# A change to a kernel

A Trainium2 kernel in raw Bass. Each change is traced through the code before it is run; then its result is given, and at the end why.

## The inputs

From the reference program:

~~~python
D_MODEL = 2048
BATCH = 1
SEQ = 256
DEPTH = 1
SB_HEADS = 4
SB_HEAD_DIM = 256
SB_WIDTH = SB_HEADS * SB_HEAD_DIM
Q_BLOCK = 128
K_BLOCK = 128
GM_GROUPS = 4
GM_CHUNK = 128
GM_WIDTH = 512
GM_GROUP_DIM = GM_WIDTH // GM_GROUPS
S5_WIDTH = 512
S5_GROUP_DIM = 16
S5_GROUPS = S5_WIDTH // S5_GROUP_DIM
S5_STATE = 64
S5_DT_MIN = 1e-3
S5_DT_MAX = 1e-1
N_BRANCH = 3
MEM_LEN = 256
X_HEADS = 4
X_HEAD_DIM = 128
X_WIDTH = X_HEADS * X_HEAD_DIM
FFN_HIDDEN = ((8 * D_MODEL + 3 * 256 - 1) // (3 * 256)) * 256
RMS_EPS = 1e-6
OFF_Q = SB_WIDTH
OFF_K = OFF_Q + SB_WIDTH
OFF_V = OFF_K + SB_WIDTH
OFF_GM = OFF_V + 2 * GM_WIDTH
OFF_S5 = OFF_GM + S5_WIDTH
N_IN = OFF_S5 + N_BRANCH * D_MODEL
kernel_name = "hybrid_sb_gmlp_s5_gated_block"
~~~

The reference program's inputs, by name, type and shape:

~~~text
x: float32 [1, 256, 2048]
mem: float32 [1, 256, 2048]
mix_pre_gain: float32 [1, 2048]
mix_post_gain: float32 [1, 2048]
w_in: float32 [1, 2048, 10752]
gm_v_gain: float32 [1, 512]
gm_w_s: float32 [1, 4, 128, 128]
gm_b_s: float32 [1, 4, 128]
s5_lam_re: float32 [1, 32, 64]
s5_lam_im: float32 [1, 32, 64]
s5_log_dt: float32 [1, 32]
s5_b_re: float32 [1, 32, 64, 16]
s5_b_im: float32 [1, 32, 64, 16]
s5_c_re: float32 [1, 32, 16, 64]
s5_c_im: float32 [1, 32, 16, 64]
s5_d: float32 [1, 512]
s5_w_glu: float32 [1, 512, 1024]
w_br_a: float32 [1, 1024, 2048]
w_br_b: float32 [1, 512, 2048]
w_br_c: float32 [1, 512, 2048]
w_out: float32 [1, 2048, 2048]
xattn_pre_gain: float32 [1, 2048]
xattn_post_gain: float32 [1, 2048]
mem_gain: float32 [1, 2048]
w_xq: float32 [1, 2048, 512]
w_xkv: float32 [1, 2048, 1024]
w_xo: float32 [1, 512, 2048]
ffn_pre_gain: float32 [1, 2048]
ffn_post_gain: float32 [1, 2048]
w_ffn_in: float32 [1, 2048, 11264]
w_ffn_out: float32 [1, 5632, 2048]
~~~

## The kernel

This version passes the check below. Parts that the changes do not touch are left out, as marked.

~~~python
from contextlib import ExitStack
import math
import concourse.bass as bass
from concourse import mybir
F32 = mybir.dt.float32
F32R = mybir.dt.float32r
ACT = mybir.ActivationFunctionType
ALU = mybir.AluOpType
AX = mybir.AxisListType
P = 128
HALVES = 2
SEQ = P * HALVES
D = 2048
NC = 512
KT = D // P
UK = 2
RING = 4
CU = KT // UK
HEADS, HDIM = 4, 256
GROUPS, GCHUNK = 4, 128
S5_PAIRS, S5_TILES = 16, 4
STATE, GCH = 64, 16
XHEADS, XDIM = 4, 128
FFN = 5632
OFF_GATES = 3072 + 1024 + 512
OFF_S5 = 3072 + 1024
EPS = 1e-6
U_S5, U_PRE, U_PROJ, U_MID, U_GLU, U_GATE = 0, 8, 24, 88, 104, 108
U_BR, U_OUT, U_MK, U_XQ, U_MV = 172, 204, 236, 244, 252
U_XO, U_FI, U_FO, U_END = 260, 268, 444, 532
G_S5, G_PRE, G_PROJ, G_MID, G_GLU, G_GATE, G_BR, G_OUT, G_MK, G_XQ, G_MV, G_XO, G_FI, G_FO = (
    0, 1, 3, 11, 13, 15, 23, 35, 39, 40, 41, 42, 46, 68)
T_X, T_GLU, T_BR, T_MEM, T_X1, T_X2, T_FFN = 0, 8, 10, 18, 26, 34, 42
N_X, N_GM, N_Y1, N_MEM, N_X1, N_Y2, N_X2, N_Y3 = range(8)
C_MIX, C_XAT, C_MEM, C_FFN, C_LRE, C_LIM, C_LDT, C_D, C_BS, C_END = 0, 16, 32, 48, 64, 80, 96, 112, 116, 120
# ... lines 36 to 43 left out
        self.engine, self.sem, self.count, self.offset = engine, sem, 0, 0
# ... lines 45 to 54 left out
def trunk(nc, x, mem, mix_pre_gain, mix_post_gain, w_in, gm_v_gain, gm_w_s, gm_b_s,
# ... lines 56 to 58 left out
    with ExitStack() as ctx:
# ... lines 60 to 65 left out
        def sem(name):
            return ctx.enter_context(nc.semaphore(name))
# ... lines 68 to 70 left out
        xT_hi = at("xT_hi", 48, [KT, SEQ], F32R)
        xT_lo = at("xT_lo", 64, [KT, SEQ], F32R)
# ... lines 73 to 76 left out
        ycT_hi = at("ycT_hi", 96, [4, SEQ], F32R)
        ycT_lo = at("ycT_lo", 100, [4, SEQ], F32R)
        gT_hi = at("gT_hi", 112, [4, SEQ], F32R)
        gT_lo = at("gT_lo", 116, [4, SEQ], F32R)
# ... lines 81 to 83 left out
        yc = at("yc", 128, [HALVES, NC])
        gates = at("gates", 132, [12, HALVES, NC])
# ... lines 86 to 96 left out
        rows = at("rows", 192, [P])
# ... lines 98 to 109 left out
        sig_g = at("sig_g", 132, [HALVES, NC])
# ... lines 111 to 124 left out
        xres = at("xres", 180, [HALVES, D])
        mg = at("mg", 196, [HALVES, NC])
        mt = at("mt", 200, [NC])
        mT_hi = at("mT_hi", 80, [KT, SEQ], F32R)
        mT_lo = at("mT_lo", 96, [KT, SEQ], F32R)
        mq = at("mq", 112, [HALVES, NC])
        yg = at("yg", 116, [HALVES, D])
        post_gain = at("post_gain", 132, [D])
        k_tok = at("k_tok", 140, [HALVES, XHEADS, XDIM])
        v_tok = at("v_tok", 144, [HALVES, XHEADS, XDIM])
        q_tok = at("q_tok", 148, [HALVES, XHEADS, XDIM])
        kxT = at("kxT", 152, [XHEADS, SEQ])
        qxT = at("qxT", 156, [XHEADS, SEQ])
        prob = at("prob", 160, [XHEADS, HALVES, SEQ])
        pT = at("pT", 168, [XHEADS, 2, SEQ])
        oT_hi = at("oT_hi", 176, [XHEADS, SEQ], F32R)
        oT_lo = at("oT_lo", 196, [XHEADS, SEQ], F32R)
        xsm = at("xsm", 200, [4, XHEADS * HALVES])
        hT_hi = at("hT_hi", 80, [FFN // P, SEQ], F32R)
        hT_lo = at("hT_lo", 124, [FFN // P, SEQ], F32R)
        silu_g = at("silu_g", 168, [HALVES, NC])
        hb = at("hb", 172, [HALVES, NC])
        yg3 = at("yg3", 48, [HALVES, D])
        post_gain3 = at("post_gain3", 64, [D])
        junk = at("junk", 202.5, [NC])
        ident = at("ident", 204.5, [P])
# ... lines 151 to 157 left out
        rstd = at("rstd", 207.6875, [8, HALVES])
        halfpi = at("halfpi", 207.75, [1])
        scrap = at("scrap", 207.78125, [4])
        acc = ps("acc", [P, HALVES, NC])
# ... lines 162 to 168 stand in the diff
        acc_taken = [sem("acc0_taken"), sem("acc1_taken")]
        turned, turn_hi, turn_lo = sem("turned"), sem("turn_hi"), sem("turn_lo")
        inv_ready, rstd_ready = sem("inv_ready"), sem("rstd_ready")
        act_own, dve_own, pool_own = sem("act_own"), sem("dve_own"), sem("pool_own")
        x_landed = [sem(f"x_landed{i}") for i in range(4)]
        gain_row_landed, rows_landed, ldt_spread = sem("gain_row_landed"), sem("rows_landed"), sem("ldt_spread")
# ... lines 175 to 181 left out
        s5_x, s5_y, s5_ysb, s5_gelu, gT_hi_ready, gT_ready = (
# ... lines 183 to 190 left out
        ws_landed, ws_turned, wsT_ready, mixed_done, yb_ready, yb_turned, yb_hi, yb_lo = (
            sem("ws_landed"), sem("ws_turned"), sem("wsT_ready"), sem("mixed_done"), sem("yb_ready"),
            sem("yb_turned"), sem("yb_hi"), sem("yb_lo"))
        mg_ready, xres_landed, gain_landed, mq_landed, mq_squared = (
            sem("mg_ready"), sem("xres_landed"), sem("gain_landed"), sem("mq_landed"), sem("mq_squared"))
        squared, x1_ready, x2_ready = sem("squared"), sem("x1_ready"), sem("x2_ready")
        k_turned, kx_ready, q_turned, qx_ready = sem("k_turned"), sem("kx_ready"), sem("q_turned"), sem("qx_ready")
        xz_done, xmax_ready, xexp_done, xp_ready, p_turned, pT_ready, xo_done, xo_hi, xo_lo = (
            sem("xz_done"), sem("xmax_ready"), sem("xexp_done"), sem("xp_ready"), sem("p_turned"),
            sem("pT_ready"), sem("xo_done"), sem("xo_hi"), sem("xo_lo"))
        silu_ready, hb_ready, out_ready, out_landed = (
            sem("silu_ready"), sem("hb_ready"), sem("out_ready"), sem("out_landed"))
        block = ctx.enter_context(nc.Block())
        def kview(w):
            return w.rearrange("(k p) n -> p k n", p=P)
        w_in_k, w_glu_k, wa_k, wb_k, wc_k = (kview(w[0]) for w in (w_in, s5_w_glu, w_br_a, w_br_b, w_br_c))
        w_out_k, w_xq_k, w_xkv_k, w_xo_k = (kview(w[0]) for w in (w_out, w_xq, w_xkv, w_xo))
        w_fi_k, w_fo_k = kview(w_ffn_in[0]), kview(w_ffn_out[0])
# ... lines 209 to 212 left out
        def _(sp_):
# ... lines 214 to 217 left out
            def load_chunk(u, j0, w, col, units, k0=0):
                for j in range(units):
                    load(u + j0 + j, (j0 + j) % RING,
                         w[:, k0 + UK * j:k0 + UK * (j + 1), bass.ds(col, NC)])
            def load_x(n):
                sp_.dma_start(x_tok[:, :, n * NC:(n + 1) * NC], x_v[:, :, n * NC:(n + 1) * NC]).then_inc(x_landed[n], 16)
            load_x(0)
            load_chunk(U_S5, 0, w_in_k, OFF_S5, 1)
            load_x(1)
            load_chunk(U_S5, 1, w_in_k, OFF_S5, 1, UK)
# ... lines 228 to 234 stand in the diff
                for c in range(2):
                    load_chunk(i * 16 + U_PROJ, CU * c, w_in_k, i * (2 * NC) + c * NC, CU)
            for c in range(2):
# ... lines 238 to 254 left out
            with sp_.Fori(0, 11) as i:
                load_chunk(i * 16 + U_FI, 0, w_fi_k, i * NC, CU)
                load_chunk(i * 16 + U_FI, CU, w_fi_k, i * NC + FFN, CU)
            with sp_.Fori(0, 2) as i:
                for c in range(2):
                    load_chunk(i * 44 + U_FO, 22 * c, w_fo_k, i * (2 * NC) + c * NC, 22)
            for n in range(4):
                sp_.wait_ge(out_ready, n + 1)
                sp_.dma_start(out_v[:, :, n * NC:(n + 1) * NC], xres[:, :, n * NC:(n + 1) * NC]).then_inc(out_landed, 16)
            sp_.wait_ge(out_landed, 64)
        @block.gpsimd
        def _(pool):
            own = Chain(pool, pool_own)
# ... lines 268 to 295 left out
            for k in range(7):
                L = 1 << k
# ... lines 298 to 346 left out
            g.dma_start(post_gain[:], mix_post_gain[0:1].to_broadcast([P, D])).then_inc(gain_landed, 16)
# ... lines 348 to 350 left out
            for h in range(HALVES):
                pool.wait_ge(acc_taken[h], G_OUT + 4)
            g.dma_start(post_gain[:], xattn_post_gain[0:1].to_broadcast([P, D])).then_inc(gain_landed, 16)
            pool.wait_ge(unit_used, U_FO)
            g.dma_start(post_gain3[:], ffn_post_gain[0:1].to_broadcast([P, D])).then_inc(gain_landed, 16)
        @block.scalar
        def _(act):
            own = Chain(act, act_own)
            a_ = nc.scalar
            def r_of(n, h):
                return rstd[:, n, h:h + 1]
            def split(ub, qb, j):
# ... lines 363 to 365 left out
                act.wait_ge(w_landed[j % RING], (qb + j // RING + 1) * 16)
                if not isinstance(u, int) or u >= RING:
                    act.wait_ge(unit_used, u - (RING - 1))
                a_.activation(w_hi[:, j % RING], raw[:, j % RING], ACT.Copy).then_inc(hi_ready, 1)
            def wait_acc(h, g, u_last):
                if h == 0:
# ... lines 372 to 381 stand in the diff
                    a_.activation(d, src, func, scale=r_of(norm, h) if norm is not None else 1.0).then_inc(acc_taken[h], 1)
            def square(g, u_last, n, col, before, b=0):
                for h in range(HALVES):
                    wait_acc(h, g, u_last)
                    a_.activation(junk[:], bank(b, h), ACT.Square,
                                  accum_out=ss[:, n % 4, h, bass.ds(col, 1)]).then_inc(squared, 1)
# ... lines 388 to 393 left out
            def turn_hi_parts(t, dst, k0, gain=None):
                for b in range(2):
                    act.wait_ge(turned, t + b + 1)
                    if gain is None:
                        last = a_.activation(dst[:, bass.ds(k0 + 2 * b, 2)].rearrange("p k t -> p (k t)"), tr[:, b], ACT.Copy)
                    else:
                        for k in range(2):
                            last = a_.activation(dst[:, bass.ds(k0 + (2 * b + k), 1)].rearrange("p k t -> p (k t)"),
                                                 tr[:, b, k * SEQ:(k + 1) * SEQ], ACT.Copy,
                                                 scale=cols[:, bass.ds(k0 + (gain + 2 * b + k), 1)])
                    last.then_inc(turn_hi, 1)
            def root(n, k):
                act.wait_ge(inv_ready, k + 1)
                a_.activation(rstd[:, n], inv[:, n], ACT.Sqrt).then_inc(rstd_ready, 1)
# ... lines 408 to 421 stand in the diff
            a_.activation(cols[:, 0:KT], side[:, 0, 0:KT], ACT.Copy).then_inc(cols_ready, 1)
            act.wait_ge(cols_ready, 1)
            turn_hi_parts(T_X, xT_hi, 0, C_MIX)
# ... lines 425 to 429 left out
            for j in range(CU):
# ... lines 431 to 442 left out
                if j == 5:
# ... lines 444 to 447 left out
                    a_.activation(sinA[:], ang[:], ACT.Sin).then_inc(prm_sin, 1)
                if j == 6:
                    root(N_X, 0)
                if j == 7:
                    act.wait_ge(rstd_ready, 1)
# ... lines 453 to 467 stand in the diff
                    if j == 0:
                        act.wait_ge(s5_turned, i + 1)
                        a_.activation(uB[:].rearrange("p a b -> p (a b)"), side[:, 0], ACT.Copy).then_inc(s5_uB, 1)
# ... lines 471 to 480 left out
            def gelu_step(j):
# ... lines 482 to 490 left out
                if j == 3:
                    root(N_GM, 1)
            gate_chunks(U_MID, U_MID // RING, G_MID, 10, 2, gelu_step)
            for j in range(4):
# ... lines 495 to 501 stand in the diff
                own.enter(i, 0, 2)
                def head_step(j):
                    if j == 1:
                        act.wait_ge(qk_turned, i + 1)
                        a_.activation(qT[:].rearrange("p a b -> p (a b)"), side[:, 0], ACT.Copy).then_inc(qT_ready, 1)
# ... lines 507 to 513 left out
                    if j == 10:
                        act.wait_ge(yb_turned, i + 1)
                        a_.activation(ybT_hi[:, bass.ds(i, 1)].rearrange("p k t -> p (k t)"), side[:, 1, SEQ:], ACT.Copy).then_inc(yb_hi, 1)
                    if j == 9:
                        act.wait_ge(lw_ready, i + 1)
                        a_.activation(wz[:], zm[:], ACT.Exp).then_inc(w_exp, 1)
                    if j == 13:
                        act.wait_ge(ya_done, i + 1)
# ... lines 522 to 533 stand in the diff
                branches(i, True)
            preload(1, ACT.Sqrt)
# ... lines 536 to 559 left out
            for j in range(CU):
                if j < 4:
                    square_quarter(N_X1, j, 10 + 2 * j)
                if j == 2:
                    act.wait_ge(k_turned, 1)
                    a_.activation(kxT[:, 0:2].rearrange("p a b -> p (a b)"), side[:, 0], ACT.Copy).then_inc(kx_ready, 1)
                if j == 5:
# ... lines 567 to 573 stand in the diff
                    for h in range(HALVES):
                        c = hd * HALVES + h
                        last = a_.activation(prob[:, hd, h], side[:, hd, h * SEQ:(h + 1) * SEQ], ACT.Exp,
# ... lines 577 to 597 stand in the diff
                split(U_MV, U_MV // RING, j + RING)
# ... lines 599 to 608 stand in the diff
                    if first and j in (0, 2):
                        turn_hi_parts(T_X2 + 4 + j, xT_hi, 8 + 2 * j, C_FFN)
                    if first and 1 <= j < 5:
# ... lines 612 to 616 left out
                    if j == 7:
                        if first:
                            act.wait_ge(rstd_ready, 7)
                        for h in range(HALVES):
                            wait_acc(h, i * 2 + G_FI, ub + j)
                            a_.activation(silu_g[:, h], acc[:, h], ACT.Silu, scale=r_of(N_X2, h)).then_inc(acc_taken[h], 1)
                    split(ub, qb, j + RING)
# ... lines 624 to 633 stand in the diff
            root(N_Y3, 7)
        @block.vector
        def _(dve):
            own = Chain(dve, dve_own)
            v_ = nc.vector
            def split(ub, j):
                u = ub + j
# ... lines 641 to 650 left out
            def turn_lo_parts(t, dst_hi, dst_lo, k0, gain=None, k0_gain=None):
                for b in range(2):
                    dve.wait_ge(turn_hi, t + b + 1)
                    if gain is None:
                        ks = bass.ds(k0 + 2 * b, 2)
                        last = v_.tensor_tensor(dst_lo[:, ks].rearrange("p k t -> p (k t)"), tr[:, b],
                                                dst_hi[:, ks].rearrange("p k t -> p (k t)").bitcast(F32), ALU.subtract)
                    else:
                        for k in range(2):
                            ks = bass.ds(k0 + (2 * b + k), 1)
                            last = v_.scalar_tensor_tensor(
                                dst_lo[:, ks].rearrange("p k t -> p (k t)"), tr[:, b, k * SEQ:(k + 1) * SEQ],
                                cols[:, bass.ds(k0 + (gain + 2 * b + k), 1)],
                                dst_hi[:, ks].rearrange("p k t -> p (k t)").bitcast(F32), ALU.mult, ALU.subtract)
                    last.then_inc(turn_lo, 1)
            def inverse(n, width, squares):
                if squares:
                    dve.wait_ge(squared, squares)
                parts = 1 if n == N_GM else 4
# ... lines 670 to 678 stand in the diff
                for h in range(HALVES):
                    q = slice(n * NC, (n + 1) * NC)
                    last = v_.scalar_tensor_tensor(xres[:, h, q], src[:, h, q], rstd[:, norm, h:h + 1],
                                                   xres[:, h, q], ALU.mult, ALU.add)
                last.then_inc(ready, 1)
            turn_lo_parts(T_X, xT_hi, xT_lo, 0, C_MIX)
# ... lines 685 to 687 left out
            dve.wait_ge(rows_landed, 16 * 8)
# ... lines 689 to 849 left out
            with dve.Fori(0, 4) as i:
                own.enter(i, 0, 2)
                ub = i * 16 + U_GATE
                for j in range(16):
# ... lines 854 to 883 left out
                    if j == 14:
                        dve.wait_ge(ya_hi, i + 1)
                        k2 = bass.ds(i * 2, 2)
                        v_.tensor_tensor(yaT_lo[:, k2].rearrange("p k t -> p (k t)"), side[:, 2],
# ... lines 888 to 899 stand in the diff
                            wait_acc(h, i * 3 + (G_BR + br), ub + j)
                            if br == 0 and h == 0:
                                dve.wait_ge(acc_taken[1], G_BR)
                            gate = gates[:, bass.ds(i + 4 * br, 1), h].rearrange("p o n -> p (o n)")
                            if br == 0:
                                v_.tensor_tensor(mg[:, h], bank(br, h), gate, ALU.mult).then_inc(acc_taken[h], 1)
                            else:
                                v_.tensor_tensor(mt[:], bank(br, h), gate, ALU.mult).then_inc(acc_taken[h], 1)
                                dve.wait_ge(acc_taken[h], i * 3 + (G_BR + br + 1))
                                last = v_.tensor_tensor(mg[:, h], mg[:, h], mt[:], ALU.add)
# ... lines 910 to 920 left out
            for n in range(4):
                for j in range(CU):
                    if n == 0 and j == 2:
                        turn_lo_parts(T_BR + 6, xT_hi, xT_lo, 12)
                    if j == 4:
# ... lines 926 to 934 stand in the diff
                    dve.wait_ge(xres_landed, 16)
                if 1 <= j < 5:
                    residual(j - 1, yg, N_Y1, x1_ready)
                if 3 <= j < 7:
                    turn_lo_parts(T_X1 + 2 * (j - 3), xT_hi, xT_lo, 4 * (j - 3), C_XAT)
                if j == 5:
                    dve.wait_ge(mq_squared, 4)
                    inverse(N_MEM, D, 0)
                split(U_MK, j + RING)
            for j in range(CU):
# ... lines 945 to 947 left out
                if j == 4:
                    inverse(N_X1, D, 18)
# ... lines 950 to 973 stand in the diff
                                         oT_hi[:, 2 * b:2 * b + 2].rearrange("p a b -> p (a b)").bitcast(F32), ALU.subtract).then_inc(xo_lo, 1)
                split(U_MV, j + RING)
            for j in range(8):
# ... lines 977 to 990 stand in the diff
                    if first and j == 0:
                        residual(3, yg, N_Y2, x2_ready)
                    if first and j in (0, 2):
                        turn_lo_parts(T_X2 + 4 + j, xT_hi, xT_lo, 8 + 2 * j, C_FFN)
                    if first and j == 5:
                        inverse(N_X2, D, 34)
                    if not first and j == 3:
                        turn_lo_parts(i * 2 + (T_FFN - 2), hT_hi, hT_lo, i * 4 - 4)
                    if j == 15:
                        if first:
                            dve.wait_ge(rstd_ready, 7)
                        for h in range(HALVES):
                            wait_acc(h, i * 2 + (G_FI + 1), ub + j)
                            dve.wait_ge(acc_taken[h], i * 2 + (G_FI + 1))
                            last = v_.scalar_tensor_tensor(hb[:, h], bank(1, h), rstd[:, N_X2, h:h + 1], silu_g[:, h],
                                                           ALU.mult, ALU.mult)
                            last.then_inc(acc_taken[h], 1)
                    split(ub, j + RING)
# ... lines 1009 to 1023 stand in the diff
        @block.tensor
        def _(pe):
            def chunk(ub, j0, g, units, hi, lo, side_step=None, first=True, last=True, k0=0, b=0, lag=1):
                for j in range(units):
                    s = (j0 + j) % RING
                    pe.wait_ge(lo_ready, ub + (j0 + j + 1))
                    for h in range(HALVES):
                        if first and j == 0 and lag:
                            pe.wait_ge(acc_taken[h], g + (1 - lag))
                        tok = slice(h * P, (h + 1) * P)
                        for k in range(UK):
                            kt = k0 + UK * j + k
                            begin, end = first and j == 0 and k == 0, last and j == units - 1 and k == UK - 1
                            pe.matmul(bank(b, h), hi[:, kt, tok], w_hi[:, s, k], start=begin, stop=False)
                            pe.matmul(bank(b, h), hi[:, kt, tok], w_lo[:, s, k], start=False, stop=False)
                            mm = pe.matmul(bank(b, h), lo[:, kt, tok], w_hi[:, s, k], start=False, stop=end)
                        if h == 0 and last and j == units - 1:
                            mm.then_inc(acc0_full, 1)
                    mm.then_inc(unit_used, 1)
                    if side_step is not None:
                        side_step(j0 + j)
            def turn(t, src):
                for b in range(2):
                    if not isinstance(t, int) or t + b >= 2:
                        pe.wait_ge(turn_lo, t + (b - 1))
                    for k in range(2):
                        for h in range(HALVES):
                            c = (2 * b + k) * P
                            tt = pe.transpose(tr[:, b, k * SEQ + h * P:k * SEQ + (h + 1) * P], src[:, h, c:c + P], ident[:])
                    tt.then_inc(turned, 1)
# ... lines 1054 to 1070 left out
            s5_units(3, 1)
            x_turn(3)
            s5_units(4, 1)
# ... lines 1074 to 1080 stand in the diff
                        pe.wait_ge(s5_staged, i + 1)
                        for h in range(HALVES):
                            pe.transpose(side[:, 0, h * P:(h + 1) * P], u_st[:, h], ident[:])
                        for r in range(2):
                            pe.transpose(side[:, 0, SEQ + r * P:SEQ + (r + 1) * P], B_st[:, r].rearrange("p q c -> p (q c)"), ident[:])
                            tt = pe.transpose(tr[:, 0, r * P:(r + 1) * P], C_st[:, r], ident[:])
# ... lines 1087 to 1095 left out
                    if j == 15:
                        pe.wait_ge(s5_x, i + 1)
                        for r, part in enumerate((m1, v_im)):
                            for q in range(4):
                                rws = slice(32 * q, 32 * q + 32)
                                mm = pe.matmul(tr[rws, 1, 0:SEQ], Cp[:, r, rws], part[:, q], start=(r == 0), stop=(r == 1))
                        mm.then_inc(s5_y, 1)
# ... lines 1103 to 1112 stand in the diff
                        pe.wait_ge(qkv_staged, i + 1)
                        for dst, src in ((0, q_st), (1, k_st)):
                            for dc in range(2):
                                for h in range(HALVES):
                                    tt = pe.transpose(side[:, dst, dc * SEQ + h * P:dc * SEQ + (h + 1) * P], src[:, dc, h], ident[:])
# ... lines 1118 to 1140 left out
                    if j == 9:
                        pe.wait_ge(yb_ready, i + 1)
                        for h in range(HALVES):
                            tt = pe.transpose(side[:, 1, SEQ + h * P:SEQ + (h + 1) * P], yb[:, h], ident[:])
                        tt.then_inc(yb_turned, 1)
                    if j == 12:
                        pe.wait_ge(wz_ready, i + 1)
                        for dc in range(2):
                            pe.matmul(side[:, 2, dc * SEQ:(dc + 1) * SEQ], v_st[:, dc, 0], wz[:, 0:SEQ], start=True, stop=False)
# ... lines 1150 to 1162 stand in the diff
                if not before:
                    pe.wait_ge(turn_lo, T_GLU + 2)
                chunk(ub, 6, i * 3 + (G_BR + 2), 2, ycT_hi, ycT_lo, b=2, lag=3)
# ... lines 1166 to 1188 left out
            def heads_turned(src, done):
                for b in range(2):
                    for hd in range(2 * b, 2 * b + 2):
                        for h in range(HALVES):
                            c = (hd % 2) * SEQ + h * P
                            tt = pe.transpose(side[:, b, c:c + P], src[:, h, hd], ident[:])
                    tt.then_inc(done, 1)
            pe.wait_ge(turn_lo, T_MEM + 8)
            chunk(U_MK, 0, G_MK, CU, mT_hi, mT_lo, x1_step, lag=2)
            def k_step(j):
                if j == 1:
# ... lines 1200 to 1207 stand in the diff
                        pe.wait_ge(acc_taken[h], G_XQ + 1)
                    pe.wait_ge(kx_ready, 2)
                    heads_turned(q_tok, q_turned)
                if j == 2:
                    pe.wait_ge(qx_ready, 2)
                    for hd in range(XHEADS):
# ... lines 1214 to 1227 stand in the diff
            for hd in range(XHEADS):
                for m in range(2):
# ... lines 1230 to 1238 stand in the diff
            x2_turn(0)
            x2_turn(1)
            for n in range(4):
                pe.wait_ge(turn_lo, T_X2 + 2 * n + 2)
# ... lines 1243 to 1245 left out
            def ffn_in(i, first):
                def step(j):
                    if j == 2:
                        for h in range(HALVES):
                            pe.wait_ge(acc_taken[h], i * 2 + G_FI)
                        turn(i * 2 + (T_FFN - 2), hb[:])
                if not first:
                    chunk(i * 16 + U_FI, 0, i * 2 + G_FI, CU, xT_hi, xT_lo, step, lag=2)
                chunk(i * 16 + U_FI, CU, i * 2 + (G_FI + 1), CU, xT_hi, xT_lo, b=1, lag=2)
# ... lines 1255 to 1267 stand in the diff
        "mem_gain", "w_xq", "w_xkv", "w_xo", "ffn_pre_gain", "ffn_post_gain", "w_ffn_in", "w_ffn_out"]
def kernel(**inputs):
    import numpy as _np
# ... lines 1271 to 1283 left out
~~~

## The check

Each version is built for the chip and then run in the instruction-level simulator with its race detector on. The run must end, and the outputs must be finite and agree with the reference within bounds. A version can fail by a data race, a semaphore race, a deadlock, NaN or inf, wrong values, a read of memory that it has not written, or a refusal by the build. The simulator fills memory that was never written with NaN and refuses most reads of bytes that still belong to an earlier tile.

## Change 1, to the kernel above

~~~diff
--- before.py
+++ after.py
@@ -162,7 +162,7 @@
         side = ps("side", [P, 4, NC])
         tr = ps("tr", [P, 2, NC])
         def bank(b, h):
-            return acc[:, h] if b == 0 else side[:, 2 * (b - 1) + h]
+            return acc[:, h] if b == 0 else tr[:, h] if b == 3 else side[:, 2 * (b - 1) + h]
         w_landed = [sem(f"w_landed{i}") for i in range(RING)]
         hi_ready, lo_ready, unit_used = sem("hi_ready"), sem("lo_ready"), sem("unit_used")
         acc0_full = sem("acc0_full")
@@ -228,7 +228,16 @@
             load_x(2)
             load_chunk(U_S5, 2, w_in_k, OFF_S5, 1, 2 * UK)
             load_x(3)
-            load_chunk(U_S5, 3, w_in_k, OFF_S5, CU - 3, 3 * UK)
+            load_chunk(U_S5, 3, w_in_k, OFF_S5, 1, 3 * UK)
+            sp_.dma_start(junk[C_LDT:C_LDT + S5_PAIRS, 0:2], s5_log_dt[0].rearrange("(q e) -> q e", e=2)).then_inc(rows_landed, 16)
+            for r0, v in ((C_LRE, s5_lam_re), (C_LIM, s5_lam_im)):
+                sp_.dma_start(rows[r0:r0 + S5_PAIRS, :].rearrange("q (e n) -> q e n", e=2),
+                              v[0].rearrange("(q e) n -> q e n", e=2)).then_inc(rows_landed, 16)
+            for r0, v in ((C_XAT, xattn_pre_gain), (C_MEM, mem_gain), (C_FFN, ffn_pre_gain)):
+                sp_.dma_start(rows[r0:r0 + KT, :], v[0].rearrange("(k p) -> k p", p=P)).then_inc(rows_landed, 16)
+            sp_.dma_start(rows[C_D:C_D + 4, :], s5_d[0].rearrange("(k p) -> k p", p=P)).then_inc(rows_landed, 16)
+            sp_.dma_start(rows[C_BS:C_BS + 4, :], gm_b_s[0]).then_inc(rows_landed, 16)
+            load_chunk(U_S5, 4, w_in_k, OFF_S5, CU - 4, 4 * UK)
             for c in range(2):
                 load_chunk(U_PRE, CU * c, w_in_k, OFF_GATES + (8 + c) * NC, CU)
             with sp_.Fori(0, 4) as i:
@@ -372,10 +381,10 @@
                     act.wait_ge(acc0_full, g + 1)
                 else:
                     act.wait_ge(unit_used, u_last + 1)
-            def take(g, u_last, dst, func, norm=None):
+            def take(g, u_last, dst, func, norm=None, b=0):
                 for h in range(HALVES):
                     wait_acc(h, g, u_last)
-                    src = acc[:, h]
+                    src = bank(b, h)
                     d = dst(h)
                     if len(d.shape) == 3:
                         src = src.rearrange("p (b c) -> p b c", c=P)
@@ -408,14 +417,6 @@
             def preload(k, func):
                 a_.activation(scrap[:, k:k + 1], halfpi[:], func)
             act.dma_start(rows[C_MIX:C_MIX + KT, :], mix_pre_gain[0].rearrange("(k p) -> k p", p=P)).then_inc(gain_row_landed, 16)
-            act.dma_start(junk[C_LDT:C_LDT + S5_PAIRS, 0:2], s5_log_dt[0].rearrange("(q e) -> q e", e=2)).then_inc(rows_landed, 16)
-            for r0, v in ((C_LRE, s5_lam_re), (C_LIM, s5_lam_im)):
-                act.dma_start(rows[r0:r0 + S5_PAIRS, :].rearrange("q (e n) -> q e n", e=2),
-                              v[0].rearrange("(q e) n -> q e n", e=2)).then_inc(rows_landed, 16)
-            for r0, v in ((C_XAT, xattn_pre_gain), (C_MEM, mem_gain), (C_FFN, ffn_pre_gain)):
-                act.dma_start(rows[r0:r0 + KT, :], v[0].rearrange("(k p) -> k p", p=P)).then_inc(rows_landed, 16)
-            act.dma_start(rows[C_D:C_D + 4, :], s5_d[0].rearrange("(k p) -> k p", p=P)).then_inc(rows_landed, 16)
-            act.dma_start(rows[C_BS:C_BS + 4, :], gm_b_s[0]).then_inc(rows_landed, 16)
             act.wait_ge(const_ready, 1)
             preload(0, ACT.Exp)
             act.wait_ge(cols_turned, 1)
@@ -453,15 +454,15 @@
                     take(G_S5, U_S5 + j, lambda h: s5u[:, :, h, :], ACT.Copy, N_X)
                 split(U_S5, 0, j + RING)
             act.dma_start(vgain[:], gm_v_gain[0:1].to_broadcast([P, NC])).then_inc(vgain_landed, 16)
-            def gate_chunks(ub, qb, g, slot, n, step):
+            def gate_chunks(ub, qb, g, slot, n, step, accs=(0, 3)):
                 for j in range(CU * n):
                     step(j)
                     if j % CU == CU - 1:
                         c = j // CU
                         take(g + c, ub + j,
-                             lambda h: gates[:, bass.ds(slot + c, 1), h, :].rearrange("p o n -> p (o n)"), ACT.Sigmoid, N_X)
+                             lambda h: gates[:, bass.ds(slot + c, 1), h, :].rearrange("p o n -> p (o n)"), ACT.Sigmoid, N_X, accs[c])
                     split(ub, qb, j + RING)
-            gate_chunks(U_PRE, U_PRE // RING, G_PRE, 8, 2, lambda j: None)
+            gate_chunks(U_PRE, U_PRE // RING, G_PRE, 8, 2, lambda j: None, (3, 0))
             with act.Fori(0, 4) as i:
                 ub, qb = i * 16 + U_PROJ, i * 4 + U_PROJ // RING
                 for j in range(16):
@@ -495,7 +496,7 @@
                 if j == 1:
                     take(G_GLU, U_GLU + j, lambda h: yc[:, h], ACT.Copy)
                 if j == 3:
-                    take(G_GLU + 1, U_GLU + j, lambda h: sig_g[:, h], ACT.Sigmoid)
+                    take(G_GLU + 1, U_GLU + j, lambda h: sig_g[:, h], ACT.Sigmoid, None, 3)
                 split(U_GLU, U_GLU // RING, j + RING)
             act.wait_ge(yc_ready, 1)
             with act.Fori(0, 4) as i:
@@ -522,12 +523,14 @@
                         a_.activation(yaT_hi[:, bass.ds(i * 2, 2)].rearrange("p k t -> p (k t)"), side[:, 2], ACT.Copy).then_inc(ya_hi, 1)
                 gate_chunks(i * 16 + U_GATE, i * 4 + U_GATE // RING, i * 2 + G_GATE, i * 2, 2, head_step)
                 own.leave(4)
-            turn_hi_parts(T_GLU, ycT_hi, 0)
             def branches(i, before):
                 ub, qb = i * 8 + U_BR, i * 2 + U_BR // RING
                 for j in range(8):
-                    if j == 1 and before:
-                        turn_hi_parts(i * 2 + (T_BR - 2), xT_hi, i * 4 - 4)
+                    if j == 1:
+                        if before:
+                            turn_hi_parts(i * 2 + (T_BR - 2), xT_hi, i * 4 - 4)
+                        else:
+                            turn_hi_parts(T_GLU, ycT_hi, 0)
                     split(ub, qb, j + RING)
             branches(0, False)
             with act.Fori(1, 4) as i:
@@ -567,7 +570,7 @@
                     root(N_X1, 4)
                 if j == 7:
                     act.wait_ge(rstd_ready, 5)
-                    take(G_XQ, U_XQ + j, lambda h: q_tok[:, h].rearrange("p a b -> p (a b)"), ACT.Copy, N_X1)
+                    take(G_XQ, U_XQ + j, lambda h: q_tok[:, h].rearrange("p a b -> p (a b)"), ACT.Copy, N_X1, 2)
                 split(U_XQ, U_XQ // RING, j + RING)
             def exps(heads):
                 for hd in heads:
@@ -577,21 +580,22 @@
                                              scale=XDIM ** -0.5, bias=xsm[:, 1, c:c + 1], accum_out=xsm[:, 2, c:c + 1])
                     last.then_inc(xexp_done, 1)
             for j in range(CU):
-                if j == 1:
+                if j == 0:
                     act.wait_ge(q_turned, 1)
                     a_.activation(qxT[:, 0:2].rearrange("p a b -> p (a b)"), side[:, 0], ACT.Copy).then_inc(qx_ready, 1)
-                if j == 4:
+                if j == 3:
                     act.wait_ge(xmax_ready, 1)
                     exps((0, 1))
+                if j == 4:
+                    exps((2, 3))
                 if j == 5:
-                    exps((2, 3))
+                    preload(2, ACT.Sqrt)
                 if j == 6:
-                    preload(2, ACT.Sqrt)
-                if j == 7:
-                    take(G_MV, U_MV + j, lambda h: v_tok[:, h].rearrange("p a b -> p (a b)"), ACT.Copy, N_MEM)
                     for hd in range(2):
                         act.wait_ge(p_turned, hd + 1)
                         a_.activation(pT[:, hd].rearrange("p a b -> p (a b)"), side[:, hd], ACT.Copy).then_inc(pT_ready, 1)
+                if j == 7:
+                    take(G_MV, U_MV + j, lambda h: v_tok[:, h].rearrange("p a b -> p (a b)"), ACT.Copy, N_MEM)
                     for b in range(2):
                         act.wait_ge(xo_done, b + 1)
                         a_.activation(oT_hi[:, 2 * b:2 * b + 2].rearrange("p a b -> p (a b)"), tr[:, b], ACT.Copy).then_inc(xo_hi, 1)
@@ -599,10 +603,11 @@
             for j in range(8):
                 if j % 2:
                     square(G_XO + j // 2, U_XO + j, N_Y2, j // 2, 18 + j - 1, j // 2 % 3)
+                if j == 7:
+                    root(N_Y2, 5)
+                    turn_hi_parts(T_X2, xT_hi, 0, C_FFN)
                 split(U_XO, U_XO // RING, j + RING)
-            root(N_Y2, 5)
-            for n in range(2):
-                turn_hi_parts(T_X2 + 2 * n, xT_hi, 4 * n, C_FFN)
+            turn_hi_parts(T_X2 + 2, xT_hi, 4, C_FFN)
             def ffn_in(i, first):
                 ub, qb = i * 16 + U_FI, i * 4 + U_FI // RING
                 for j in range(16):
@@ -624,10 +629,11 @@
             ffn_in(0, True)
             with act.Fori(1, 11) as i:
                 ffn_in(i, False)
-            turn_hi_parts(T_FFN + 20, hT_hi, 40)
             preload(3, ACT.Sqrt)
             for n in range(4):
                 for j in range(22 * n, 22 * n + 22):
+                    if j == 2:
+                        turn_hi_parts(T_FFN + 20, hT_hi, 40)
                     if j == 22 * n + 21:
                         square(G_FO + n, U_FO + j, N_Y3, n, 34 + 2 * n, n % 2)
                     split(U_FO, U_FO // RING, j + RING)
@@ -670,9 +676,11 @@
                 own.link(v_.tensor_reduce(inv[:, n], ss[:, n % 4, :, 0:parts], AX.X, ALU.add))
                 own.link(v_.tensor_scalar(inv[:, n], inv[:, n], 1.0 / width, EPS, ALU.mult, ALU.add))
                 v_.reciprocal(inv[:, n], inv[:, n]).then_inc(inv_ready, 1)
-            def gained(sq, dst, gain, col, b=0):
+            def gained(sq, dst, gain, col, b=0, norm=None):
                 for h in range(HALVES):
                     dve.wait_ge(squared, sq + h)
+                    if norm is not None and h == 1:
+                        inverse(norm, D, 0)
                     v_.tensor_tensor(dst[:, h, bass.ds(col, NC)], bank(b, h), gain[:, bass.ds(col, NC)],
                                      ALU.mult).then_inc(acc_taken[h], 1)
             def residual(n, src, norm, ready):
@@ -888,12 +896,14 @@
                                          yaT_hi[:, k2].rearrange("p k t -> p (k t)").bitcast(F32), ALU.subtract).then_inc(ya_lo, 1)
                     split(ub, j + RING)
                 own.leave(4)
-            turn_lo_parts(T_GLU, ycT_hi, ycT_lo, 0)
             def branches(i, before):
                 ub = i * 8 + U_BR
                 for j in range(8):
-                    if j == 1 and before:
-                        turn_lo_parts(i * 2 + (T_BR - 2), xT_hi, xT_lo, i * 4 - 4)
+                    if j == 1:
+                        if before:
+                            turn_lo_parts(i * 2 + (T_BR - 2), xT_hi, xT_lo, i * 4 - 4)
+                        else:
+                            turn_lo_parts(T_GLU, ycT_hi, ycT_lo, 0)
                     if j in (3, 5, 7):
                         br = (j - 3) // 2
                         for h in range(HALVES):
@@ -926,9 +936,8 @@
                         turn_lo_parts(T_MEM + 2 * n, mT_hi, mT_lo, 4 * n, C_MEM)
                     if j == 7:
                         dve.wait_ge(gain_landed, 16)
-                        gained(2 * n + 3, yg, post_gain, n * NC, n % 2)
+                        gained(2 * n + 3, yg, post_gain, n * NC, n % 2, N_Y1 if n == 3 else None)
                     split(U_OUT, CU * n + j + RING)
-            inverse(N_Y1, D, 10)
             for j in range(CU):
                 if j == 0:
                     dve.wait_ge(rstd_ready, 3)
@@ -950,24 +959,25 @@
                 split(U_XQ, j + RING)
             MX, NB, SUM, INV = range(4)
             for j in range(CU):
-                if j == 1:
+                if j == 0:
                     dve.wait_ge(q_turned, 2)
                     v_.tensor_copy(qxT[:, 2:4].rearrange("p a b -> p (a b)"), side[:, 1]).then_inc(qx_ready, 1)
-                if j == 3:
+                if j == 2:
                     dve.wait_ge(xz_done, 1)
                     own.link(v_.tensor_reduce(xsm[:, MX], side[:].rearrange("p a (h m) -> p (a h) m", h=2), AX.X, ALU.max))
                     v_.tensor_scalar(xsm[:, NB], xsm[:, MX], -(XDIM ** -0.5), None, ALU.mult).then_inc(xmax_ready, 1)
-                if j in (5, 6):
-                    for hd in (0, 1) if j == 5 else (2, 3):
+                if j in (4, 5):
+                    for hd in (0, 1) if j == 4 else (2, 3):
                         dve.wait_ge(xexp_done, hd + 1)
                         own.link(v_.reciprocal(xsm[:, INV, 2 * hd:2 * hd + 2], xsm[:, SUM, 2 * hd:2 * hd + 2]))
                         for h in range(HALVES):
                             last = v_.tensor_scalar(prob[:, hd, h], prob[:, hd, h], xsm[:, INV, 2 * hd + h:2 * hd + h + 1], None, ALU.mult)
                         last.then_inc(xp_ready, 1)
-                if j == 7:
+                if j == 6:
                     for hd in range(2, 4):
                         dve.wait_ge(p_turned, hd + 1)
                         v_.tensor_copy(pT[:, hd].rearrange("p a b -> p (a b)"), side[:, hd]).then_inc(pT_ready, 1)
+                if j == 7:
                     for b in range(2):
                         dve.wait_ge(xo_hi, b + 1)
                         v_.tensor_tensor(oT_lo[:, 2 * b:2 * b + 2].rearrange("p a b -> p (a b)"), tr[:, b],
@@ -977,14 +987,15 @@
                 if j % 2:
                     if j == 1:
                         dve.wait_ge(gain_landed, 32)
-                    gained(19 + 2 * (j // 2), yg, post_gain, (j // 2) * NC, j // 2 % 3)
+                    gained(19 + 2 * (j // 2), yg, post_gain, (j // 2) * NC, j // 2 % 3, N_Y2 if j == 7 else None)
+                if j == 7:
+                    dve.wait_ge(rstd_ready, 6)
+                    residual(0, yg, N_Y2, x2_ready)
+                    residual(1, yg, N_Y2, x2_ready)
+                    turn_lo_parts(T_X2, xT_hi, xT_lo, 0, C_FFN)
                 split(U_XO, j + RING)
-            inverse(N_Y2, D, 26)
-            dve.wait_ge(rstd_ready, 6)
-            residual(0, yg, N_Y2, x2_ready)
-            for n in range(2):
-                residual(n + 1, yg, N_Y2, x2_ready)
-                turn_lo_parts(T_X2 + 2 * n, xT_hi, xT_lo, 4 * n, C_FFN)
+            residual(2, yg, N_Y2, x2_ready)
+            turn_lo_parts(T_X2 + 2, xT_hi, xT_lo, 4, C_FFN)
             def ffn_in(i, first):
                 ub = i * 16 + U_FI
                 for j in range(16):
@@ -1009,15 +1020,15 @@
             ffn_in(0, True)
             with dve.Fori(1, 11) as i:
                 ffn_in(i, False)
-            turn_lo_parts(T_FFN + 20, hT_hi, hT_lo, 40)
             for n in range(4):
                 for j in range(22 * n, 22 * n + 22):
+                    if j == 2:
+                        turn_lo_parts(T_FFN + 20, hT_hi, hT_lo, 40)
                     if j == 22 * n + 21:
                         if n == 0:
                             dve.wait_ge(gain_landed, 48)
-                        gained(35 + 2 * n, yg3, post_gain3, n * NC, n % 2)
+                        gained(35 + 2 * n, yg3, post_gain3, n * NC, n % 2, N_Y3 if n == 3 else None)
                     split(U_FO, j + RING)
-            inverse(N_Y3, D, 42)
             dve.wait_ge(rstd_ready, 8)
             for n in range(4):
                 residual(n, yg3, N_Y3, out_ready)
@@ -1074,7 +1085,7 @@
             s5_units(5, 1)
             s5_units(6, 2)
             for c in range(2):
-                chunk(U_PRE, CU * c, G_PRE + c, CU, xT_hi, xT_lo)
+                chunk(U_PRE, CU * c, G_PRE + c, CU, xT_hi, xT_lo, b=3 - 3 * c, lag=2 * c)
             with pe.Fori(0, 4) as i:
                 def s5_step(j):
                     if j == 0:
@@ -1103,10 +1114,11 @@
                 for c in range(2):
                     chunk(i * 16 + U_PROJ, CU * c, i * 2 + (G_PROJ + c), CU, xT_hi, xT_lo, s5_step)
             for c in range(2):
-                chunk(U_MID, CU * c, G_MID + c, CU, xT_hi, xT_lo)
-            pe.wait_ge(gT_ready, 4)
+                if c == 1:
+                    pe.wait_ge(gT_ready, 4)
+                chunk(U_MID, CU * c, G_MID + c, CU, xT_hi, xT_lo, b=3 * c, lag=1 + c)
             for c in range(2):
-                chunk(U_GLU, 2 * c, G_GLU + c, 2, gT_hi, gT_lo)
+                chunk(U_GLU, 2 * c, G_GLU + c, 2, gT_hi, gT_lo, b=3 * c, lag=2)
             with pe.Fori(0, 4) as i:
                 def head_step(j):
                     if j == 0:
@@ -1150,13 +1162,16 @@
                             mm = pe.matmul(side[:, 2, dc * SEQ + P:(dc + 1) * SEQ], v_st[:, dc, 1], wz[:, SEQ:], start=False, stop=True)
                         mm.then_inc(ya_done, 1)
                 for c in range(2):
-                    chunk(i * 16 + U_GATE, CU * c, i * 2 + (G_GATE + c), CU, xT_hi, xT_lo, head_step)
-            turn(T_GLU, yc[:])
+                    chunk(i * 16 + U_GATE, CU * c, i * 2 + (G_GATE + c), CU, xT_hi, xT_lo, head_step, b=3 * c, lag=2)
             def branches(i, before):
                 def step(j):
                     if j == 1 and before:
                         pe.wait_ge(mg_ready, i)
                         turn(i * 2 + (T_BR - 2), mg[:])
+                    if j == 1 and not before:
+                        for h in range(HALVES):
+                            pe.wait_ge(acc_taken[h], G_BR)
+                        turn(T_GLU, yc[:])
                 ub = i * 8 + U_BR
                 chunk(ub, 0, i * 3 + G_BR, 4, yaT_hi, yaT_lo, step, lag=3 if before else 1)
                 chunk(ub, 4, i * 3 + (G_BR + 1), 2, ybT_hi, ybT_lo, b=1, lag=3)
@@ -1200,8 +1215,9 @@
                     for h in range(HALVES):
                         pe.wait_ge(acc_taken[h], G_MK + 1)
                     heads_turned(k_tok, k_turned)
-            pe.wait_ge(turn_lo, T_X1 + 8)
-            chunk(U_XQ, 0, G_XQ, CU, xT_hi, xT_lo, k_step)
+            for n in range(4):
+                pe.wait_ge(turn_lo, T_X1 + 2 * n + 2)
+                chunk(U_XQ, 2 * n, G_XQ, 2, xT_hi, xT_lo, k_step, first=(n == 0), last=(n == 3), k0=4 * n, b=2, lag=2)
             def soft_step(j):
                 if j == 0:
                     for h in range(HALVES):
@@ -1214,14 +1230,15 @@
                         for h in range(HALVES):
                             mm = pe.matmul(side[:, hd, h * SEQ:(h + 1) * SEQ], qxT[:, hd, h * P:(h + 1) * P], kxT[:, hd], start=True, stop=True)
                     mm.then_inc(xz_done, 1)
-            chunk(U_MV, 0, G_MV, CU, mT_hi, mT_lo, soft_step)
-            for hd in range(XHEADS):
-                pe.wait_ge(xp_ready, hd + 1)
-                for m in range(2):
-                    for h in range(HALVES):
-                        c = m * SEQ + h * P
-                        tt = pe.transpose(side[:, hd, c:c + P], prob[:, hd, h, m * P:(m + 1) * P], ident[:])
-                tt.then_inc(p_turned, 1)
+                if j == 6:
+                    for hd in range(XHEADS):
+                        pe.wait_ge(xp_ready, hd + 1)
+                        for m in range(2):
+                            for h in range(HALVES):
+                                c = m * SEQ + h * P
+                                tt = pe.transpose(side[:, hd, c:c + P], prob[:, hd, h, m * P:(m + 1) * P], ident[:])
+                        tt.then_inc(p_turned, 1)
+            chunk(U_MV, 0, G_MV, CU, mT_hi, mT_lo, soft_step, lag=2)
             for h in range(HALVES):
                 pe.wait_ge(acc_taken[h], G_MV + 1)
             pe.wait_ge(pT_ready, 4)
@@ -1230,9 +1247,11 @@
                     mm = pe.matmul(tr[:, hd // 2, (hd % 2) * SEQ:(hd % 2 + 1) * SEQ], v_tok[:, m, hd], pT[:, hd, m], start=(m == 0), stop=(m == 1))
                 if hd % 2:
                     mm.then_inc(xo_done, 1)
-            pe.wait_ge(xo_lo, 2)
-            for c in range(4):
-                chunk(U_XO, 2 * c, G_XO + c, 2, oT_hi, oT_lo, b=c % 3, lag=1 if c == 0 else 3)
+            for k in range(2):
+                pe.wait_ge(xo_lo, k + 1)
+                chunk(U_XO, k, G_XO, 1, oT_hi, oT_lo, first=(k == 0), last=(k == 1), k0=UK * k)
+            for c in range(1, 4):
+                chunk(U_XO, 2 * c, G_XO + c, 2, oT_hi, oT_lo, b=c % 3, lag=3)
             def x2_turn(n):
                 pe.wait_ge(x2_ready, n + 1)
                 turn(T_X2 + 2 * n, xres[:, :, n * NC:(n + 1) * NC])
@@ -1255,13 +1274,17 @@
             ffn_in(0, True)
             with pe.Fori(1, 11) as i:
                 ffn_in(i, False)
-            for h in range(HALVES):
-                pe.wait_ge(acc_taken[h], G_FO)
-            turn(T_FFN + 20, hb[:])
-            pe.wait_ge(turn_lo, T_FFN + 22)
-            with pe.Fori(0, 2) as i:
-                for c in range(2):
-                    chunk(i * 44 + U_FO, 22 * c, i * 2 + (G_FO + c), 22, hT_hi, hT_lo, b=c, lag=2)
+            def last_step(j):
+                if j == 1:
+                    for h in range(HALVES):
+                        pe.wait_ge(acc_taken[h], G_FO)
+                    turn(T_FFN + 20, hb[:])
+            pe.wait_ge(turn_lo, T_FFN + 20)
+            for n in range(4):
+                chunk(U_FO, 22 * n, G_FO + n, 20, hT_hi, hT_lo, last_step, last=False, b=n % 2, lag=2)
+                if n == 0:
+                    pe.wait_ge(turn_lo, T_FFN + 22)
+                chunk(U_FO, 22 * n + 20, G_FO + n, 2, hT_hi, hT_lo, first=False, k0=20 * UK, b=n % 2)
 _INS = ["x", "mem", "mix_pre_gain", "mix_post_gain", "w_in", "gm_v_gain", "gm_w_s", "gm_b_s",
         "s5_lam_re", "s5_lam_im", "s5_log_dt", "s5_b_re", "s5_b_im", "s5_c_re", "s5_c_im", "s5_d",
         "s5_w_glu", "w_br_a", "w_br_b", "w_br_c", "w_out", "xattn_pre_gain", "xattn_post_gain",
~~~

### Trace

1. The hunks, in order.
 - `bank(3, h)` becomes `tr[:, h]`.
 - SP takes over eight small loads into `rows` and `junk` (`rows_landed`); the Scalar queue loses them.
 - `take` gains `b`. PRE, MID, GLU and GATE alternate banks 0 and 3 with new `lag` values.
 - `turn(T_GLU)` and its readers move into `branches(0)`.
 - XQ moves to bank 2 and is split in four. The softmax steps move earlier by one unit, and the probability transposes enter `soft_step(6)`.
 - `gained` runs `inverse` before its h=1 product.
 - XO group 0 is split by `xo_lo`. The first X2 turn is handled at j == 7.
 - The last hidden turn moves into the FO loop, and PE's FO loop is unrolled in 20+2 units.

2. SP loads. Eight DMAs (1+2+3+1+1) still give 128, matching `dve.wait_ge(rows_landed, 16 * 8)`. They follow S5 units 0 to 3, which fill four fresh ring slots, and precede unit 4, the first that reuses one. Nothing printed blocks them. The resumed load is `j0=4`, `k0=4*UK`, `CU-4` units, so kt 8..15 is complete. Does a Scalar `Square` into `junk` lose an order? Issue by the Scalar queue never ordered DMA completion (the Trainium skill, DMA page: wait for the full increment), so the protecting wait had to exist already; its lines are left out.

3. PRE. c=0 uses b=3 with `lag=0`, hence no wait. `tr` was last used by the X turns, and S5 units consume xT after their `turn_lo`; the last of those waits sits in left-out lines. c=1 uses bank 0, g=2, and waits `acc_taken >= 1`, the S5 take. `accs=(3, 0)` matches `3 - 3*c`. PROJ i=0 has g=3, lag 1, and waits 3, so both PRE takes are over before `s5_step(0)` transposes into `tr[:, 0]`.

4. MID. c=0: g=11, bank 0, waits 11. c=1: g=12, bank 3, lag 2, waits 11, after `gT_ready >= 4`, which follows the S5 output in `tr[:, 1]` through to gT. Can that wait deadlock? PE stops with `unit_used` = U_MID+8. Scalar passes j=7 (its split needs U_MID+8), runs `gelu_step(8)`, and sticks at the split needing U_MID+9. Gelu work at j ≤ 8 is therefore reachable. The body at lines 482 to 490 is left out; only `root(N_GM, 1)` at j=3 shows. This stays a residual uncertainty.

5. GLU: c=0, g=13, waits 12, which is bank 0's MID take; c=1, g=14, waits 13, which is bank 3's MID take. GATE at trip i: c=0 has g=15+2i and waits 14+2i; bank 0 was last used by group 13+2i. c=1 has g=16+2i and waits 15+2i; bank 3 was last used by 14+2i. For i=3 these waits are 20 and 21, also exact. Scalar reads through accs (0,3) and, for GLU, bank 0 then 3. Does `head_step` use `tr`? The visible parts use `side` only; lines 1118 to 1140 are left out.

6. T_GLU. `step(1)` waits `acc_taken >= 23` on both halves, so gate i=3 has left `tr`. Scalar passed `yc_ready` before the gates, so yc is final. `turn` waits `turn_lo` 7 and 8, both already met. Scalar and Vector handle it at j=1, before splitting unit 5, while PE needs only unit 1. PE waits `turn_lo >= 10` before its ycT chunk. yg overlaps yc's bytes but is first written in OUT.

7. OUT tail. With n=3, `gained(9, ...)` waits 9 then 10; `inverse(N_Y1, D, 0)` follows the 10, equal to the removed `inverse(N_Y1, D, 10)`. XO uses 25 and 26, FO 41 and 42, matching the removed constants. Inverse order is unchanged, so `inv_ready` indices hold.

8. XQ. g=40, bank 2 (`side` 2,3), lag 2, waits `acc_taken >= 39`; those banks were last used by branch 2, g=34. The four calls give j0 = 0,2,4,6 and k0 = 0,4,8,12, slots 0..3 twice; start occurs only for n=0, and `acc0_full` rises once. K transposes write `side` 0,1, disjoint banks. Scalar takes with b=2.

9. MV. g=41, bank 0, waits 40, the MK take. `soft_step(0)` waits 41 before transposing q; scores reach `side` 2,3 only after that. Scalar handles qx at j=0, Vector its half at j=0. Vector's maximum at j=2 needs PE unit 2, split long before. Scalar exps heads 0,1 at j=3 and 2,3 at j=4; Vector normalises at j=4 and 5; PE transposes after unit 6. Could PE starve? Unit 6 was split in iteration j=2. Copies at j=6 need `p_turned`, posted before unit 7, which was split at j=3. No cycle. Each `xp_ready` follows the exp read of its `side` bank, so overwriting is ordered.

10. XO. PE waits `acc_taken >= 42` and `pT_ready >= 4`. The two one-unit calls use kt 0,1 after `xo_lo` 1 and kt 2,3 after 2, one start and one stop. At j=7 Scalar's `root` waits inv 6, and Vector posts it inside `gained`, then waits rstd 6. Residual 0 releases `x2_turn(0)` (needs `turn_lo` 34, present). Residual 1 and `turn_lo` 35, 36 release `x2_turn(1)`. PE has finished XO by then and needs none of the delayed splits.

11. FO. PE waits `turn_lo >= 62`, which trip i=10 supplies (t=60). n=0 uses kt 0..39; bank 0 waits 67, the take of group 66. `last_step` fires only at j=1, since later groups pass j ≥ 22; it waits 68 and turns `hb`. Scalar and Vector serve it at j=2. The final two units wait `turn_lo >= 64` and use kt 40..43. n=1,2,3 wait 68, 69, 70, exact for alternating banks. `acc0_full` rises once per group, because the 20-unit call has `last=False`.

12. Mixed increments of `acc_taken`: can Vector and Scalar swap? Scalar's MK and first FFN takes follow residual-dependent turns or rstd waits, its later FFN takes follow the turns of `hb`, and Vector's FFN take waits on Scalar's. FO follows Vector's own increment of 68.

13. The riskiest new access is bank 3 at MID c=1, closed by `pe.wait_ge(gT_ready, 4)`; its left-out gelu schedule is the remaining doubt. Every printed count agrees, so the forecast is a pass.

Verdict before the run: it passes the check (chance of passing: 85 in 100).

### Result

The version failed with a data race.

~~~text
RaceCondition: Single-core race (core 0)
READ(yg3_128) without proper synchronization with prior op WRITE(yg3_128) which is DVE instruction #1047, but this READ is only synchronized with DVE instructions through #1046.
Prior Instruction I-4502 : DVE TensorTensor out=[dt.float32@yg3_128_set+3584:[[4096, 128], [1, 512]]] in=[dt.float32@side_set+512:[[2048, 128], [1, 512]], dt.float32@post_gain3_129_set+1536:[[2048, 128], [1, 512]]] op=AluOpType.mult  update:S[acc1_taken]++1
Current Instruction I-4511 : DVE TensorScalarPtr out=[dt.float32@xres_106_set+3584:[[4096, 128], [1, 512]]] in=[dt.float32@yg3_128_set+3584:[[4096, 128], [1, 512]], dt.float32@rstd_139_set+15:[[16, 128], [1, 1]], dt.float32@xres_106_set+3584:[[4096, 128], [1, 512]]] op0=AluOpType.mult reverse0=False op1=AluOpType.add reverse1=False apply_transpose=False is_tensor_scalar_addr=False is_scalar_tensor_tensor=True is_tensor_tensor_scan=False negate_second_output=False  update:S[out_ready]++1
~~~

## Trying a fix

The read at `yg3` offset 3584 = 2048 + 1536 is `residual(3, yg3, N_Y3, out_ready)` at h=1; the unordered write is the last h=1 product in `gained`. Before the change `inverse(N_Y3, D, 42)` followed both products, so `inv_ready`, Scalar's `root(N_Y3, 7)` and `rstd_ready >= 8` also proved that product complete. Now `inverse(norm, D, 0)` runs before it and the chain covers only earlier instructions; queue order does not order the read. The product itself raises `acc_taken[1]` from G_FO + 3 to G_FO + 4, a count to wait for that keeps the early `inverse`. The same slip is harmless at the other two calls: before `residual(3, ...)` for N_Y1 and N_Y2, Vector passes `turn_hi` waits that depend on `x1_ready` or `x2_ready` from residual 0, issued after the product.

~~~diff
--- before.py
+++ after.py
@@ -1031,4 +1031,5 @@
                     split(U_FO, j + RING)
             dve.wait_ge(rstd_ready, 8)
+            dve.wait_ge(acc_taken[1], G_FO + 4)
             for n in range(4):
                 residual(n, yg3, N_Y3, out_ready)
~~~

`acc_taken[1]` stands at 68 after the last hidden take, and four FO products bring it to 72, which is G_FO + 4. The wait follows the last product in Vector's own queue and names its increment, so it closes the reported pair and cannot deadlock. The h=0 product precedes `inverse` and stays covered. The reported read is near the program's end, so few hidden orderings remain; a wrong value in an earlier section is the main risk. Chance of passing: 92 in 100.

The patched version passed the check.

The run confirms that naming the product's own increment clears the report; the patched version was not run on a chip. The patch cures the fault and keeps the early `inverse`. Its wait stands ahead of all four residuals, though only `residual(3, ...)` at h=1 needs it, so the first three could start without it. That N_Y1 is harmless rests partly on PE's left-out X1 turn; for N_Y2 the printed `x2_turn` shows it. No run tested either alone.

## Why change 1 failed

The deciding rule is that program order on the Vector engine does not make a read-after-write safe (the Trainium skill's VectorE page): it needs a wait or an explicit drain. Until the change, the inverse's signal stood behind both products and supplied it. The page measures stale data only between consecutive ops and says that one intervening DVE op removes it. Seven residual ops intervene here, so a chip would likely be unharmed; not run.

The trace in hindsight. Step 7 went wrong. It called the moved `inverse(N_Y1, D, 0)` "equal to the removed" call because it follows the same count of squares. The counts and the `inv_ready` indices do hold, but the two placements are not equal: the step did not check the other job of the old one, standing behind both products. Following `rstd_ready` back from the four residuals of the FO tail to its reciprocal would have shown the last product uncovered. Step 11 counted the PE waits of FO and never visited this tail.

The same reordering at N_Y1 and N_Y2 needed the same question. At N_Y2 the printed path from `x2_ready` through the turns to `turn_hi` answers it. At N_Y1 part of that path is left out. Step 2 inferred a protecting wait without seeing it, and step 13 named MID as the riskiest access, which the result does not support.

To carry over. When an instruction that signals is moved ahead of another on the same engine, list every later access that relied on that signal to cover the overtaken instruction, and check that it is ordered by that instruction's own semaphore, by a chain that starts at a later compute instruction or drain of that engine, or, for an access on the same engine, by an explicit drain between the two.
